# A change to a kernel

A Trainium2 kernel in Tile. Each change is traced through the code before it is run; then its result is given, and at the end why.

## The inputs

From the reference program:

~~~python
D_MODEL = 1024
BATCH = 1
SEQ = 1024
DEPTH = 1
D_MIX = 2 * D_MODEL
D_POOL = D_MIX // 2
D_MLSTM = D_MIX - D_POOL
POOL_WINDOWS = (2, 4, 8, 16)
N_POOL_GROUPS = len(POOL_WINDOWS)
POOL_GROUP_DIM = D_POOL // N_POOL_GROUPS
N_HEADS = 4
HEAD_DIM = D_MLSTM // N_HEADS
QKV_BLOCK = 4
N_QKV_BLOCKS = D_MLSTM // QKV_BLOCK
CONV_WIDTH = 5
CHUNK = 128
N_DIRS = 2
EPS = 1e-6
NEG_INF = -1e30
D_MIX_2 = D_MODEL
HEAD_DIM_2 = 64
W_A = D_MIX_2 // 4
W_B = D_MIX_2 // 4
W_C = D_MIX_2 - W_A - W_B
N_HEADS_A = W_A // HEAD_DIM_2
N_Q_HEADS = W_C // HEAD_DIM_2
GQA_GROUP = 4
N_KV_HEADS = N_Q_HEADS // GQA_GROUP
KV_W = N_KV_HEADS * HEAD_DIM_2
CONV_WIDTH_2 = 31
CONV_PAD = CONV_WIDTH_2 // 2
WINDOW = 128
BLOCK = 128
N_BUCKETS = 32
MAX_DISTANCE = 128
LN_EPS = 1e-5
NEG_INF_2 = -1e30
DEEPNORM_ALPHA = (2 * DEPTH) ** 0.25
DEEPNORM_BETA = (8 * DEPTH) ** -0.25
SPLITS = (W_A, W_A, W_A,
          W_B, W_B, W_B,
          W_C, KV_W, KV_W, W_C)
_drawn_inputs = setup_inputs
def setup_inputs(seed=0):
    out = dict(first_inputs(seed))
    for name, value in second_inputs(seed + 1).items():
        if name != "x":
            out[name + "_2"] = value
    return out
def setup_inputs(seed=0):
    import zlib
    import numpy as np
    out = dict(_drawn_inputs(seed))
    spreads = {}
    factors = {'conv_b': 3.953,
     'ln_in_b_2': 2.77,
     'gmlp_ln_g_2': 8.0,
     'gmlp_ln_b_2': 53.043,
     'b_spatial_2': 6.273,
     'conv_b_2': 8.0,
     'conv_ln_g_2': 8.0,
     'conv_ln_b_2': 39.963,
     'attn_sink_2': 64.0,
     'rel_bias_2': 5.475,
     'post_ln_b_2': 2.737}
    for name, (base, spread) in spreads.items():
        noise = np.random.default_rng([zlib.crc32(name.encode()), seed]).standard_normal(out[name].shape)
        drawn = base * np.exp(spread * noise) if base else spread * noise
        out[name] = __import__('jax').numpy.asarray(drawn.astype(out[name].dtype))
    for name, factor in factors.items():
        out[name] = (out[name] * factor).astype(out[name].dtype)
    return out
~~~

## The kernel

This version passes the check below. Parts that the changes do not touch are left out, as marked.

~~~python
import math
from contextlib import ExitStack
import numpy as np
import concourse.bass as bass
import concourse.tile as tile
from concourse import mybir
F32 = mybir.dt.float32
F32R = mybir.dt.float32r
BF16 = mybir.dt.bfloat16
AF = mybir.ActivationFunctionType
ALU = mybir.AluOpType
DRAM = bass.MemoryType.DRAM
PSUM = bass.MemoryType.PSUM
P = 128
S = 1024
NJ = S // P
D = 1024
KD = D // P
NH = 4
HD = 256
WINDOWS = (2, 4, 8, 16)
NB = 64 // 2
EPS = 1e-6
LN_EPS = 1e-5
BIG = 1e30
ALPHA = 2.0 ** 0.25
GELU_C = math.sqrt(2.0 / math.pi)
V_GIN, V_PSC, V_CB, V_MHW, V_SKIP, V_CW = 0, 8, 16, 24, 32, 40
V_CW2, V_CB2, V_CLG, V_CLB, V_BS, V_EDGE = 80, 142, 144, 146, 148, 152
NV = 212
class Net:
# ... lines 32 to 37 left out
    def pool(self, stack, name, side="left", bufs=1):
        return stack.enter_context(
            self.tc.tile_pool(name=name, bufs=bufs, side=side, reuse_waits="tile")
        )
    def t(self, pool, shape, tag, dt=F32, bufs=None):
        return pool.tile(shape, dt, tag=tag, name=self.name(tag), bufs=bufs)
    def bank(self, tag="b"):
        return self.ps.tile([P, 512], F32, tag=tag, name=self.name(tag))
    def load(self, dst, src):
        self.nc.sync.dma_start(dst, src)
    def split(self, src, hi, lo, lo_eng):
        self.nc.scalar.activation(hi, src, AF.Copy)
        lo_eng.tensor_tensor(lo, src, hi.bitcast(F32), ALU.subtract)
    def mm(self, *args, **kw):
        self.nc.tensor.matmul(*args, **kw)
    def tr(self, out, in_, n=P):
        self.nc.tensor.transpose(out, in_, self.ident[:n, :n])
    def weight(self, src, lo_eng=None):
        raw = self.t(self.ws, [P, KD, P], "raw")
        self.load(raw[:], src)
        hi = self.t(self.ws, [P, KD, P], "whi", F32R)
        lo = self.t(self.ws, [P, KD, P], "wlo", F32R)
        self.split(raw[:], hi[:], lo[:], lo_eng or self.nc.gpsimd)
        return hi, lo
# ... lines 62 to 78 stand in the diff
            out, in_, self.mhalf[:, 0:1].to_broadcast([P, n]), ALU.pow
        )
    def setup(self, stack):
# ... lines 82 to 91 left out
        self.vec = self.t(c, [P, NV], "vec")
# ... lines 93 to 95 left out
        self.hvec = self.t(c, [P, V_BS], "hvec")
        nc.vector.tensor_scalar(self.hvec[:], self.vec[:, 0:V_BS], 0.5, None, ALU.mult)
        d = self.dram
# ... lines 99 to 104 stand in the diff
        self.d_sk = d.tile([KD, P, S], F32, name="d_sk")
        self.d_m = d.tile([2, NJ, NH, P], F32, name="d_m")
        self.d_w = d.tile([2, NJ, NH, P], F32, name="d_w")
        self.d_dc = d.tile([2, NH, NJ], F32, name="d_dc")
        self.d_bias = d.tile([8, P, 512], F32, name="d_bias")
    def bias_rows(self):
        with ExitStack() as st:
            p = self.pool(st, "biasp")
            oh = self.t(p, [33, 512], "oh")
            self.load(oh[:], self.a["onehot"])
            rb = self.t(p, [33, 8], "rb")
            self.nc.vector.memset(rb[32:33, :], -BIG)
            self.load(rb[0:32, :], self.a["rel_bias"])
            b = self.bank()
            self.mm(b[0:8, :], rb[:], oh[:], start=True, stop=True)
            sb = self.t(p, [8, 512], "sb")
            self.nc.vector.tensor_copy(sb[:], b[0:8, :])
            self.load(self.d_bias[:], sb[:, None, :].to_broadcast([8, P, 512]))
# ... lines 123 to 152 left out
    def zgate(self, banks, out):
        nc = self.nc
        for h in range(2):
            sl = slice(h * 512, h * 512 + 512)
            nc.scalar.activation(out[:, sl], banks[h][:], AF.Tanh, scale=0.5)
            nc.vector.scalar_tensor_tensor(
                out[:, sl], out[:, sl], 1.0, banks[h][:], ALU.add, ALU.mult
            )
    def pool_branch(self, uhi, ulo, yhi, ylo):
        nc, a = self.nc, self.a
# ... lines 163 to 176 stand in the diff
                        nc.scalar.activation(
                            u[:, PADL + h * 512 : PADL + h * 512 + 512], banks[h][:], AF.Copy
# ... lines 179 to 185 stand in the diff
                        )
                        cur, step = nxt, step * 2
# ... lines 188 to 214 left out
                for i in range(2):
                    m = 2 * g + i
                    for h in range(2):
# ... lines 218 to 226 left out
                        nc.vector.scalar_tensor_tensor(
                            zz[i][:, sl], b[:], self.hvec[:, V_PSC + m : V_PSC + m + 1], zz[i][:, sl], ALU.mult, ALU.mult
                        )
                    self.split(zz[i][:], yhi[:, m, :], ylo[:, m, :], nc.vector)
# ... lines 231 to 240 stand in the diff
                    self.split(
                        raw[:], hi[:, :, q * P : (q + 1) * P], lo[:, :, q * P : (q + 1) * P], nc.gpsimd
# ... lines 243 to 259 left out
    def mx_branch(self, uhi, ulo, cT, sts, gacc):
        nc, a = self.nc, self.a
        with ExitStack() as st:
# ... lines 263 to 266 left out
            for i in range(KD):
# ... lines 268 to 327 left out
                if i % 2 == 1:
                    h = i // 2
                    for j0 in range(0, NJ, 4):
# ... lines 331 to 339 left out
                                    stop=k == 1,
                                )
# ... lines 342 to 352 stand in the diff
                wz = self.t(p, [P, S], "wz", bufs=2)
                nc.gpsimd.tensor_scalar(
                    wz[:], z[:], self.hvec[:, V_MHW + i : V_MHW + i + 1], 0.0, ALU.mult, ALU.add
                )
                self.load(self.d_wz[i], wz[:])
                nc.vector.scalar_tensor_tensor(
                    z[:], cT[:, i, :], self.hvec[:, V_SKIP + i : V_SKIP + i + 1], z[:], ALU.mult, ALU.mult
                )
                self.load(self.d_sk[i], z[:])
# ... lines 362 to 453 left out
    def ln_head_out(self, p, hs, j):
        nc = self.nc
        st6 = self.t(p, [P, NH, 6], "st6", bufs=2)
        mv = self.t(p, [P, NH, 2], "mv", bufs=2)
        for h in range(NH):
            nc.vector.bn_stats(st6[:, h, :], hs[:, j, h * HD : (h + 1) * HD])
            nc.vector.bn_aggr(mv[:, h, :], st6[:, h, :])
        rs = self.t(p, [P, NH], "rs", bufs=2)
# ... lines 462 to 476 stand in the diff
        self.load(wz[:], self.d_wz[:, :, tk].rearrange("k p t -> p k t"))
        sk = self.t(p, [P, KD, P], "skl", bufs=2)
        self.load(sk[:], self.d_sk[:, :, tk].rearrange("k p t -> p k t"))
        for q in range(2):
# ... lines 481 to 486 left out
            nc.vector.tensor_tensor(wq, b[:], wq, ALU.mult)
            nc.gpsimd.tensor_tensor(o, wq, sq, ALU.add)
# ... lines 489 to 499 stand in the diff
                    j = step if d == 0 else NJ - 1 - step
                    tk = slice(j * P, (j + 1) * P)
                    rcol = [d * 32 + h for h in range(NH)]
# ... lines 503 to 531 left out
                    if step < NJ - 1:
                        cn = self.t(p, [P, D], "cl", bufs=3)
# ... lines 534 to 541 stand in the diff
                        o = b[:, 0 : HD + 1]
                        self.mm(o, pt[:, h, :], vt[:, h, :], start=True, stop=step == 0)
# ... lines 544 to 556 left out
                        rd = self.t(p, [P, 1], "rd", bufs=8)
# ... lines 558 to 564 stand in the diff
                            for k in range(2):
                                sb = self.bank()
# ... lines 567 to 570 left out
                                else:
                                    x = (d * NH + h) * NJ + j
                                    nc.vector.scalar_tensor_tensor(
# ... lines 574 to 576 left out
                                        sb[:, 0 : HD + 1],
                                        ALU.mult,
# ... lines 579 to 585 stand in the diff
        st6 = self.t(p, [P, 2, 6], "ls6", bufs=2)
        mv = self.t(p, [P, 2], "lmv", bufs=2)
        for q in range(2):
            nc.vector.bn_stats(st6[:, q, :], x[:, q * 512 : (q + 1) * 512])
        nc.vector.bn_aggr(mv[:], st6[:].rearrange("p a b -> p (a b)"))
        ve = self.t(p, [P, 1], "lve", bufs=2)
        rs = self.t(p, [P, 1], "lrs", bufs=2)
        nc.vector.tensor_scalar(ve[:], mv[:, 1:2], eps, None, ALU.add)
        self.rsqrt(rs[:], ve[:], 1)
        nc.vector.tensor_scalar(x, x, mv[:, 0:1], rs[:], ALU.subtract, ALU.mult)
    def bcast_row(self, pool, r, tag):
        t = self.t(pool, [P, D], tag)
        self.load(t[:], self.a["rows"][r : r + 1, :].to_broadcast([P, D]))
        return t
    def out_m(self, hs, x2hi, x2lo):
        nc, a = self.nc, self.a
# ... lines 602 to 643 stand in the diff
                for q in range(2):
                    b = self.bank()
# ... lines 646 to 648 left out
                    nc.scalar.activation(x2hi[:, 4 * q : 4 * q + 4, tk], b3, AF.Copy)
# ... lines 650 to 796 stand in the diff
                b = self.bank()
# ... lines 798 to 812 left out
            for q in range(2):
                sl = slice(q * 512, q * 512 + 512)
                for i in range(2):
                    b = self.bank()
# ... lines 817 to 823 stand in the diff
                    )
# ... lines 825 to 831 stand in the diff
        with ExitStack() as st:
            p = self.pool(st, "spa")
            wsT = self.t(p, [P, 4, P], "wsT")
            self.load(wsT[:], a["w_sT"])
            lg = self.t(p, [P, HD], "lg")
# ... lines 837 to 843 stand in the diff
                for q in range(2):
                    raw = self.t(self.ws, [P, KD, P], "raw")
                    self.load(raw[:], a["w_in_2"][16 + 2 * c + q])
                    sl = slice(q * P, (q + 1) * P)
                    self.split(raw[:], hi[:, :, sl], lo[:, :, sl], nc.gpsimd)
                for j in range(NJ):
# ... lines 850 to 866 stand in the diff
                    nc.scalar.activation(t1[:], t1[:], AF.Tanh, scale=GELU_C)
                    nc.vector.scalar_tensor_tensor(o, t1[:], 1.0, z, ALU.add, ALU.mult)
                    if c == 1:
                        st6 = self.t(p, [P, 6], "as6", bufs=2)
                        mv = self.t(p, [P, 2], "amv", bufs=2)
# ... lines 872 to 876 left out
                        self.rsqrt(rs[:], ve[:], 1)
                        nc.vector.tensor_scalar(rs[:], rs[:], 0.5, None, ALU.mult)
# ... lines 879 to 891 stand in the diff
                self.mm(b[:], wsT[:, h, :], gv[:, :, es], start=True, stop=True)
                t = self.t(p, [P, NJ, 64], "st", bufs=2)
# ... lines 894 to 942 stand in the diff
        )
        self.ws = pools
# ... lines 945 to 951 stand in the diff
            ust = ExitStack()
            up = self.pool(ust, "up", side="right")
            uhi = self.t(up, [P, KD, S], "uhi", F32R)
            ulo = self.t(up, [P, KD, S], "ulo", F32R)
# ... lines 956 to 961 stand in the diff
                self.pool_branch(uhi, ulo, yhi, ylo)
# ... lines 963 to 966 left out
            with ExitStack() as st:
                self.wstream(st)
# ... lines 969 to 976 stand in the diff
            hs = self.t(hp, [P, NJ, D], "big")
            xst = ExitStack()
# ... lines 979 to 981 left out
            xp = self.pool(xst, "xp", side="right")
            x2hi = self.t(xp, [P, KD, S], "x2hi", F32R)
# ... lines 984 to 996 stand in the diff
    def arr(n):
# ... lines 998 to 1006 left out
    w2 = mt(arr("w_in_2")[0])
    order = list(range(12, 16)) + [16, 17] + list(range(18, 22)) + list(range(6, 12)) + list(range(0, 6))
# ... lines 1009 to 1028 left out
        right = w - 1 - left
# ... lines 1030 to 1032 left out
    cw = arr("conv_w")[0].reshape(5, KD, P).transpose(2, 1, 0).reshape(P, 40)
# ... lines 1034 to 1074 left out
~~~

## The check

Each version is built for the chip and then run in the instruction-level simulator with its race detector on. The run must end, and the outputs must be finite and agree with the reference within bounds. A version can fail by a data race, a semaphore race, a deadlock, NaN or inf, wrong values, a read of memory that it has not written, or a refusal by the build. The simulator fills memory that was never written with NaN and refuses most reads of bytes that still belong to an earlier tile. Tile gives a tile its slot at its first write; tiles of one tag take their slots in the order in which the code first writes them, while other ready work may be reordered; a deadlock over slots is found when the kernel is built.

## Change 1, to the kernel above

~~~diff
--- before.py
+++ after.py
@@ -62,17 +62,13 @@
     def proj_t(self, src, xhi, xlo, lo_eng=None):
         whi, wlo = self.weight(src, lo_eng)
         banks = [self.bank("pj"), self.bank("pj")]
-        for w, xs in ((whi, (xhi, xlo)), (wlo, (xhi,))):
-            for k in range(KD):
-                for x in xs:
-                    for h in range(2):
-                        self.mm(
-                            banks[h][:],
-                            w[:, k, :],
-                            x[:, k, h * 512 : (h + 1) * 512],
-                            start=(w is whi and x is xhi and k == 0),
-                            stop=(w is wlo and k == KD - 1),
-                        )
+        for h in range(2):
+            sl = slice(h * 512, (h + 1) * 512)
+            n = 0
+            for w, x in ((whi, xhi), (whi, xlo), (wlo, xhi)):
+                for k in range(KD):
+                    self.mm(banks[h][:], w[:, k, :], x[:, k, sl], start=n == 0, stop=n == 3 * KD - 1)
+                    n += 1
         return banks
     def rsqrt(self, out, in_, n):
         self.nc.gpsimd.tensor_tensor(
@@ -99,6 +95,7 @@
         self.d_h = d.tile([S, D], F32, name="d_h")
         self.d_x2 = d.tile([S, D], F32, name="d_x2")
         self.d_q = d.tile([KD, P, S], F32, name="d_q")
+        self.d_qq = d.tile([4, P, S], F32, name="d_qq")
         self.d_v = d.tile([NJ, P, D], F32, name="d_v")
         self.d_c = d.tile([NJ, P, D], F32, name="d_c")
         self.d_wz = d.tile([KD, P, S], F32, name="d_wz")
@@ -163,14 +160,15 @@
         PADL = 8
         with ExitStack() as st:
             p = self.pool(st, "poolb")
-            for g, w in enumerate(WINDOWS):
+            pu = self.pool(st, "poolu")
+            for g, w in reversed(list(enumerate(WINDOWS))):
                 left = (w - 1) // 2
                 right = w - 1 - left
                 phi = self.t(p, [P, 2, S], "phi", F32R, bufs=1)
                 plo = self.t(p, [P, 2, S], "plo", F32R, bufs=1)
                 for i in range(2):
                     banks = self.proj_t(a["w_in"][2 * g + i], uhi, ulo)
-                    u = self.t(p, [P, S + 16], "u", bufs=2)
+                    u = self.t(pu, [P, S + 16], "u", bufs=2)
                     nc.gpsimd.memset(u[:, 0:PADL], 0.0)
                     nc.gpsimd.memset(u[:, PADL + S :], 0.0)
                     for h in range(2):
@@ -179,7 +177,7 @@
                         )
                     cur, n, step = u, S + 16, 1
                     while step < w:
-                        nxt = self.t(p, [P, S + 16], "s", bufs=2)
+                        nxt = self.t(pu, [P, S + 16], "s", bufs=2)
                         n -= step
                         nc.vector.tensor_tensor(
                             nxt[:, 0:n], cur[:, 0:n], cur[:, step : step + n], ALU.add
@@ -231,10 +229,11 @@
     def out_pool(self, yhi, ylo):
         nc, a = self.nc, self.a
         with ExitStack() as st:
-            p = self.pool(st, "outp", side="right")
+            ab = [self.pool(st, f"outp{q}", side="right") for q in range(2)]
+            p = self.pool(st, "outx", side="right")
             for c in range(4):
-                hi = self.t(p, [P, KD, 256], "ohi", F32R, bufs=2)
-                lo = self.t(p, [P, KD, 256], "olo", F32R, bufs=2)
+                hi = self.t(ab[c % 2], [P, KD, 256], f"ohi{c % 2}", F32R)
+                lo = self.t(ab[c % 2], [P, KD, 256], f"olo{c % 2}", F32R)
                 for q in range(2):
                     raw = self.t(self.ws, [P, KD, P], "raw")
                     self.load(raw[:], a["w_out"][0, 2 * c + q])
@@ -342,11 +341,13 @@
                         nc.scalar.activation(
                             sts[:, j0 : j0 + 4, h, :], b[:].rearrange("p (j t) -> p j t", t=P), AF.Copy
                         )
-    def mz_branch(self, uhi, ulo, cT):
+    def mz_branch(self, uhi, ulo, cT, gacc, gsm):
         nc, a = self.nc, self.a
         with ExitStack() as st:
             p = self.pool(st, "mzp")
             for i in range(KD):
+                if i == 2:
+                    self.gates(gacc, gsm)
                 banks = self.proj_t(a["w_in"][24 + i], uhi, ulo)
                 z = self.t(p, [P, S], "mz", bufs=2)
                 self.zgate(banks, z)
@@ -462,15 +463,13 @@
         ve = self.t(p, [P, NH], "ve", bufs=2)
         nc.vector.tensor_scalar(ve[:], mv[:, :, 1], EPS, None, ALU.add)
         self.rsqrt(rs[:], ve[:], NH)
+        nb = self.t(p, [P, NH], "nb", bufs=2)
+        nc.vector.scalar_tensor_tensor(nb[:], mv[:, :, 0], -1.0, rs[:], ALU.mult, ALU.mult)
         hn = self.t(p, [P, D], "hn", bufs=2)
         for h in range(NH):
-            nc.vector.tensor_scalar(
-                hn[:, h * HD : (h + 1) * HD],
-                hs[:, j, h * HD : (h + 1) * HD],
-                mv[:, h, 0:1],
-                rs[:, h : h + 1],
-                ALU.subtract,
-                ALU.mult,
+            sl = slice(h * HD, (h + 1) * HD)
+            nc.scalar.activation(
+                hn[:, sl], hs[:, j, sl], AF.Identity, bias=nb[:, h : h + 1], scale=rs[:, h : h + 1]
             )
         tk = slice(j * P, (j + 1) * P)
         wz = self.t(p, [P, KD, P], "wzl", bufs=2)
@@ -489,11 +488,12 @@
     def mlstm(self, hs, sts):
         nc = self.nc
         with ExitStack() as st:
+            pb = self.pool(st, "mlsb", side="right")
             p = self.pool(st, "mls", side="right")
             C = {}
             for d in range(2):
                 for h in range(NH):
-                    C[d, h] = self.t(p, [P, 2, HD + 1], f"C{d}{h}")
+                    C[d, h] = self.t(pb, [P, 2, HD + 1], f"C{d}{h}")
             done = set()
             for step in range(NJ):
                 for d in range(2):
@@ -534,8 +534,8 @@
                         self.load(cn[:], self.d_c[j])
                         for h in range(NH):
                             sl = slice(h * HD, (h + 1) * HD)
-                            nc.vector.tensor_scalar(
-                                cn[:, sl], cn[:, sl], self.wsN[:, j, rcol[h] : rcol[h] + 1], None, ALU.mult
+                            nc.scalar.activation(
+                                cn[:, sl], cn[:, sl], AF.Copy, scale=self.wsN[:, j, rcol[h] : rcol[h] + 1]
                             )
                     for h in range(NH):
                         b = self.bank("pj")
@@ -558,7 +558,7 @@
                         nc.vector.reciprocal(rd[:], den[:])
                         hsl = hs[:, j, h * HD : (h + 1) * HD]
                         if j not in done:
-                            nc.vector.tensor_scalar(hsl, b[:, 0:HD], rd[:], None, ALU.mult)
+                            nc.scalar.activation(hsl, b[:, 0:HD], AF.Copy, scale=rd[:])
                         else:
                             nc.vector.scalar_tensor_tensor(hsl, b[:, 0:HD], rd[:], hsl, ALU.mult, ALU.add)
                         if step < NJ - 1:
@@ -579,7 +579,7 @@
                                         ALU.add,
                                     )
                     if j in done:
-                        self.ln_head_out(p, hs, j)
+                        self.ln_head_out(pb, hs, j)
                     done.add(j)
     def ln_full(self, p, x, eps):
         nc = self.nc
@@ -602,42 +602,46 @@
         with ExitStack() as st:
             p = self.pool(st, "wm")
             go, g2, b2 = (self.bcast_row(p, r, f"row{r}") for r in range(3))
-            his, los = [], []
-            for c in range(2):
-                hi = self.t(p, [P, KD, 512], f"mhi{c}", F32R)
-                lo = self.t(p, [P, KD, 512], f"mlo{c}", F32R)
+            hp = self.pool(st, "wmh")
+            pw = self.pool(st, "wmw")
+            w4 = self.pool(st, "wm4")
+            def weights(c):
+                hi = self.t(pw, [P, KD, 512], f"mhi{c}", F32R)
+                lo = self.t(pw, [P, KD, 512], f"mlo{c}", F32R)
                 for q in range(4):
-                    raw = self.t(p, [P, KD, P], "raw", bufs=2)
+                    raw = self.t(w4, [P, KD, P], "w4", bufs=4)
                     self.load(raw[:], a["w_out"][1, 4 * c + q])
                     sl = slice(q * P, (q + 1) * P)
                     self.split(raw[:], hi[:, :, sl], lo[:, :, sl], nc.gpsimd if q % 2 else nc.vector)
-                his.append(hi)
-                los.append(lo)
-            for j in (4, 3, 5, 2, 6, 1, 7, 0):
-                tk = slice(j * P, (j + 1) * P)
-                yh = self.t(p, [P, KD, P], "yh", F32R, bufs=1)
-                yl = self.t(p, [P, KD, P], "yl", F32R, bufs=1)
+                return hi, lo
+            def start(j):
+                yh = self.t(w4, [P, KD, P], "w4", F32R, bufs=4)
+                yl = self.t(w4, [P, KD, P], "w4", F32R, bufs=4)
                 y = hs[:, j, :].rearrange("p (k t) -> p k t", t=P)
                 self.split(y, yh[:], yl[:], nc.vector)
-                h = self.t(p, [P, D], "h", bufs=2)
-                self.load(h[:], self.d_h[tk, :])
-                for c in range(2):
-                    b = self.bank("pj")
-                    n = 0
+                h = self.t(hp, [P, D], "h", bufs=2)
+                self.load(h[:], self.d_h[j * P : (j + 1) * P, :])
+                return yh, yl, h
+            def half(c, yh, yl, h):
+                b = self.bank("pj")
+                n = 0
+                hi, lo = ws[c]
+                for yy, w in ((yh, hi), (yh, lo), (yl, hi)):
                     for k in range(KD):
-                        for yy, w in ((yh, his[c]), (yh, los[c]), (yl, his[c])):
-                            self.mm(b[:], yy[:, k, :], w[:, k, :], start=n == 0, stop=n == 3 * KD - 1)
-                            n += 1
-                    sl = slice(c * 512, c * 512 + 512)
-                    nc.vector.tensor_tensor(h[:, sl], h[:, sl], b[:], ALU.add)
-                junk = self.t(p, [P, D], "junk", BF16, bufs=1)
-                ss = self.t(p, [P, 1], "ss", bufs=2)
+                        self.mm(b[:], yy[:, k, :], w[:, k, :], start=n == 0, stop=n == 3 * KD - 1)
+                        n += 1
+                sl = slice(c * 512, c * 512 + 512)
+                nc.vector.tensor_tensor(h[:, sl], h[:, sl], b[:], ALU.add)
+            def finish(j, h):
+                tk = slice(j * P, (j + 1) * P)
+                junk = self.t(hp, [P, D], "junk", BF16, bufs=1)
+                ss = self.t(hp, [P, 1], "ss", bufs=2)
                 nc.scalar.activation(junk[:], h[:], AF.Square, accum_out=ss[:])
                 nc.vector.tensor_scalar(ss[:], ss[:], 1.0 / D, EPS, ALU.mult, ALU.add)
-                r = self.t(p, [P, 1], "r", bufs=2)
+                r = self.t(hp, [P, 1], "r", bufs=2)
                 self.rsqrt(r[:], ss[:], 1)
                 nc.vector.scalar_tensor_tensor(h[:], h[:], r[:], go[:], ALU.mult, ALU.mult)
-                self.ln_full(p, h[:], LN_EPS)
+                self.ln_full(hp, h[:], LN_EPS)
                 nc.gpsimd.tensor_tensor(h[:], h[:], g2[:], ALU.mult)
                 nc.gpsimd.tensor_tensor(h[:], h[:], b2[:], ALU.add)
                 self.load(self.d_x2[tk, :], h[:])
@@ -650,147 +654,64 @@
                     nc.vector.tensor_tensor(
                         x2lo[:, 4 * q : 4 * q + 4, tk], b3, x2hi[:, 4 * q : 4 * q + 4, tk].bitcast(F32), ALU.subtract
                     )
-    def attention(self, xhi, xlo, y2):
+            ws = [weights(0)]
+            order = (4, 3, 5, 2, 1, 0, 6, 7)
+            first = [start(j) for j in order[:2]]
+            for y in first:
+                half(0, *y)
+            ws.append(weights(1))
+            for j, y in zip(order, first):
+                half(1, *y)
+                finish(j, y[2])
+            for j in order[2:]:
+                y = start(j)
+                half(0, *y)
+                half(1, *y)
+                finish(j, y[2])
+    def background(self, gen):
+        self.bg = gen
+    def tick(self, n=None):
+        while self.bg is not None and (n is None or n > 0):
+            try:
+                next(self.bg)
+            except StopIteration:
+                self.bg = None
+            if n is not None:
+                n -= 1
+    def conf_front(self, p, xhi, xlo, acc):
         nc, a = self.nc, self.a
-        with ExitStack() as st:
-            p = self.pool(st, "att")
-            bias = self.t(p, [P, 8, 384], "bias")
-            d = self.d_bias[:]
-            self.load(
-                bias[:], bass.AP(tensor=d.tensor, offset=d.offset + 127, ap=[[511, P], [P * 512, 8], [1, 384]])
-            )
-            sink = self.t(p, [P, 8], "sink")
-            self.load(sink[:], a["sink"][None, :].to_broadcast([P, 8]))
-            kT = self.t(p, [P, 2, S], "kT")
-            banks = self.proj_t(a["w_in_2"][4], xhi, xlo)
+        yps = []
+        for i in range(2):
+            tb = self.t(p, [P, S], "tb", bufs=1)
+            banks = self.proj_t(a["w_in_2"][12 + i], xhi, xlo)
             for h in range(2):
-                sl = slice(h * 512, h * 512 + 512)
-                for kv in range(2):
-                    src = banks[h][kv * 64 : kv * 64 + 64, :]
-                    nc.scalar.activation(kT[0:64, kv, sl], src, AF.Copy)
-                    nc.vector.tensor_copy(kT[64:128, kv, sl], src)
-            vT = self.t(p, [P, S], "vT")
-            vn = self.t(p, [P, NJ, P], "vn")
-            banks = self.proj_t(a["w_in_2"][5], xhi, xlo)
+                nc.scalar.activation(tb[:, h * 512 : h * 512 + 512], banks[h][:], AF.Tanh, scale=0.5)
+            yp = self.t(p, [P, S + 30], f"yp{i}", bufs=1)
+            nc.gpsimd.memset(yp[:, 0:15], 0.0)
+            nc.gpsimd.memset(yp[:, S + 15 :], 0.0)
+            banks = self.proj_t(a["w_in_2"][10 + i], xhi, xlo)
             for h in range(2):
-                nc.scalar.activation(vT[:, h * 512 : h * 512 + 512], banks[h][:], AF.Copy)
-            for q in range(2):
-                b = self.bank()
-                for n in range(4):
-                    self.tr(b[:, n * P : (n + 1) * P], vT[:, (4 * q + n) * P : (4 * q + n + 1) * P])
-                nc.scalar.activation(vn[:, 4 * q : 4 * q + 4, :], b[:].rearrange("p (n c) -> p n c", c=P), AF.Copy)
-            qT = self.t(p, [P, 4, S], "qT")
-            sg = self.t(p, [P, 4, S], "sg")
-            for i in range(4):
-                banks = self.proj_t(a["w_in_2"][i], xhi, xlo)
-                for h in range(2):
-                    nc.scalar.activation(qT[:, i, h * 512 : h * 512 + 512], banks[h][:], AF.Copy, scale=0.125)
-            for i in range(4):
-                banks = self.proj_t(a["w_in_2"][6 + i], xhi, xlo)
-                self.zgate(banks, sg[:, i, :])
-            for n in range(NJ):
-                tq = slice(n * P, (n + 1) * P)
-                k0 = max(n - 1, 0) * P
-                k1 = min(n + 2, NJ) * P
-                nk = k1 - k0
-                bo = k0 - (n - 1) * P
-                mx = self.t(p, [P, 8], "mx", bufs=2)
-                sm = self.t(p, [P, 8], "sm", bufs=2)
-                nm = self.t(p, [P, 8], "nm", bufs=2)
-                sc = []
-                for h in range(8):
-                    b = self.bank("pj")
-                    pr = slice((h % 2) * 64, (h % 2) * 64 + 64)
-                    self.mm(b[:, 0:nk], qT[pr, h // 2, tq], kT[pr, h // 4, k0:k1], start=True, stop=True)
-                    s = self.t(p, [P, 384], "s", bufs=9)
-                    nc.vector.tensor_tensor_reduce(
-                        out=s[:, 0:nk],
-                        in0=b[:, 0:nk],
-                        in1=bias[:, h, bo : bo + nk],
-                        scale=1.0,
-                        scalar=-BIG,
-                        op0=ALU.add,
-                        op1=ALU.max,
-                        accum_out=mx[:, h : h + 1],
-                    )
-                    sc.append(s)
-                nc.vector.tensor_tensor(mx[:], mx[:], sink[:], ALU.max)
-                nc.vector.tensor_scalar(nm[:], mx[:], -1.0, None, ALU.mult)
-                es = self.t(p, [P, 8], "es", bufs=2)
-                nc.vector.tensor_tensor(es[:], sink[:], mx[:], ALU.subtract)
-                nc.scalar.activation(es[:], es[:], AF.Exp)
-                ob = self.bank()
-                for h in range(8):
-                    s = sc[h]
-                    nc.scalar.activation(
-                        s[:, 0:nk], s[:, 0:nk], AF.Exp, bias=nm[:, h : h + 1], accum_out=sm[:, h : h + 1]
-                    )
-                    b = self.bank()
-                    nb = nk // P
-                    for q in range(nb):
-                        self.tr(b[:, q * P : (q + 1) * P], s[:, q * P : (q + 1) * P])
-                    pT = self.t(p, [P, 384], "pT", bufs=3)
-                    if h % 2:
-                        nc.scalar.activation(pT[:, 0:nk], b[:, 0:nk], AF.Copy)
-                    else:
-                        nc.vector.tensor_copy(pT[:, 0:nk], b[:, 0:nk])
-                    kv = h // 4
-                    for q in range(nb):
-                        self.mm(
-                            ob[:, h * 64 : h * 64 + 64],
-                            pT[:, q * P : (q + 1) * P],
-                            vn[:, k0 // P + q, kv * 64 : kv * 64 + 64],
-                            start=q == 0,
-                            stop=q == nb - 1,
-                        )
-                nc.vector.tensor_tensor(sm[:], sm[:], es[:], ALU.add)
-                rd = self.t(p, [P, 8], "rd", bufs=2)
-                nc.vector.reciprocal(rd[:], sm[:])
-                nc.vector.tensor_scalar(rd[:], rd[:], 0.5, None, ALU.mult)
-                on = self.t(p, [P, 8, 64], "on", bufs=2)
-                nc.vector.tensor_tensor(
-                    on[:],
-                    ob[:].rearrange("p (h e) -> p h e", e=64),
-                    rd[:, :, None].to_broadcast([P, 8, 64]),
-                    ALU.mult,
+                nc.vector.scalar_tensor_tensor(
+                    yp[:, 15 + h * 512 : 527 + h * 512], tb[:, h * 512 : h * 512 + 512], 1.0, banks[h][:], ALU.add, ALU.mult
                 )
-                o2 = on[:].rearrange("p h e -> p (h e)")
-                b = self.bank()
-                for i in range(4):
-                    self.tr(b[:, i * P : (i + 1) * P], o2[:, i * P : (i + 1) * P])
-                nc.vector.tensor_tensor(
-                    y2[:, 4:8, tq], b[:].rearrange("p (i t) -> p i t", t=P), sg[:, :, tq], ALU.mult
-                )
-    def conformer(self, xhi, xlo, y2):
-        nc, a = self.nc, self.a
-        with ExitStack() as st:
-            p = self.pool(st, "conf")
-            acc = self.t(p, [P, 2, S], "acc")
-            bgt = self.t(p, [P, 2, S], "bgt")
+            yps.append(yp)
+        def conv():
             for i in range(2):
-                tb = self.t(p, [P, S], "tb", bufs=1)
-                banks = self.proj_t(a["w_in_2"][12 + i], xhi, xlo)
-                for h in range(2):
-                    nc.scalar.activation(tb[:, h * 512 : h * 512 + 512], banks[h][:], AF.Tanh, scale=0.5)
-                yp = self.t(p, [P, S + 30], "yp", bufs=1)
-                nc.gpsimd.memset(yp[:, 0:15], 0.0)
-                nc.gpsimd.memset(yp[:, S + 15 :], 0.0)
-                banks = self.proj_t(a["w_in_2"][10 + i], xhi, xlo)
-                for h in range(2):
-                    nc.vector.scalar_tensor_tensor(
-                        yp[:, 15 + h * 512 : 527 + h * 512], tb[:, h * 512 : h * 512 + 512], 1.0, banks[h][:], ALU.add, ALU.mult
-                    )
                 cw = V_CW2 + 31 * i
                 nc.vector.tensor_scalar(
-                    acc[:, i, :], yp[:, 0:S], self.hvec[:, cw : cw + 1], self.vec[:, V_CB2 + i : V_CB2 + i + 1], ALU.mult, ALU.add
+                    acc[:, i, :], yps[i][:, 0:S], self.hvec[:, cw : cw + 1], self.vec[:, V_CB2 + i : V_CB2 + i + 1], ALU.mult, ALU.add
                 )
+                yield
                 for k in range(1, 31):
                     nc.vector.scalar_tensor_tensor(
-                        acc[:, i, :], yp[:, k : k + S], self.hvec[:, cw + k : cw + k + 1], acc[:, i, :], ALU.mult, ALU.add
-                    )
-            for i in range(2):
-                banks = self.proj_t(a["w_in_2"][14 + i], xhi, xlo)
-                self.zgate(banks, bgt[:, i, :])
+                        acc[:, i, :], yps[i][:, k : k + S], self.hvec[:, cw + k : cw + k + 1], acc[:, i, :], ALU.mult, ALU.add
+                    )
+                    yield
+        self.background(conv())
+    def conf_back(self, acc, y2):
+        nc = self.nc
+        with ExitStack() as st:
+            p = self.pool(st, "conf")
             mv = self.t(p, [P, NJ, 2], "cmv")
             yn = self.t(p, [P, NJ, HD], "yn")
             for j in range(NJ):
@@ -817,7 +738,7 @@
                     for j in range(4):
                         self.tr(b[:, j * P : (j + 1) * P], yn[:, 4 * q + j, i * P : (i + 1) * P])
                     z = self.t(p, [P, 512], "cz", bufs=2)
-                    th = self.t(p, [P, 512], "cth", bufs=2)
+                    th = self.t(p, [P, 512], "cth", bufs=1)
                     gl, bl = V_CLG + i, V_CLB + i
                     nc.scalar.activation(
                         z[:], b[:], AF.Identity, scale=hg[:, gl : gl + 1], bias=hg[:, bl : bl + 1]
@@ -825,7 +746,7 @@
                     nc.scalar.activation(th[:], z[:], AF.Tanh)
                     nc.vector.scalar_tensor_tensor(z[:], th[:], 1.0, z[:], ALU.add, ALU.mult)
                     nc.vector.scalar_tensor_tensor(
-                        y2[:, 2 + i, sl], z[:], 0.5, bgt[:, i, sl], ALU.mult, ALU.mult
+                        y2[:, 2 + i, sl], z[:], 0.5, y2[:, 2 + i, sl], ALU.mult, ALU.mult
                     )
     def spatial(self, xhi, xlo, y2):
         nc, a = self.nc, self.a
@@ -837,7 +758,8 @@
             lb = self.t(p, [P, HD], "lb")
             self.load(lg[:], a["rows"][5:6, 0:HD].to_broadcast([P, HD]))
             self.load(lb[:], a["rows"][5:6, HD : 2 * HD].to_broadcast([P, HD]))
-            bufs = [self.t(p, [P, NJ, HD], f"ga{c}") for c in range(3)]
+            gu = self.t(p, [P, NJ, HD], "gu")
+            gv = self.t(p, [P, NJ, HD], "gv")
             for c in (1, 0, 2):
                 hi = self.t(p, [P, KD, HD], "ahi", F32R, bufs=1)
                 lo = self.t(p, [P, KD, HD], "alo", F32R, bufs=1)
@@ -850,17 +772,19 @@
                     tk = slice(j * P, (j + 1) * P)
                     b = self.bank("pj")
                     n = 0
-                    for k in range(KD):
-                        for x, w in ((xhi, hi), (xhi, lo), (xlo, hi)):
+                    for x, w in ((xhi, hi), (xhi, lo), (xlo, hi)):
+                        for k in range(KD):
                             self.mm(b[:, 0:HD], x[:, k, tk], w[:, k, :], start=n == 0, stop=n == 3 * KD - 1)
                             n += 1
-                    o = bufs[c][:, j, :]
                     z = b[:, 0:HD]
+                    t1 = self.t(p, [P, HD], "g1", bufs=3)
                     if c == 2:
-                        nc.scalar.activation(o, z, AF.Tanh, scale=0.5)
-                        nc.vector.scalar_tensor_tensor(o, o, 1.0, z, ALU.add, ALU.mult)
+                        nc.scalar.activation(t1[:], z, AF.Tanh, scale=0.5)
+                        nc.vector.scalar_tensor_tensor(t1[:], t1[:], 1.0, z, ALU.add, ALU.mult)
+                        nc.gpsimd.tensor_tensor(gu[:, j, :], gu[:, j, :], t1[:], ALU.mult)
+                        self.tick(1)
                         continue
-                    t1 = self.t(p, [P, HD], "g1", bufs=2)
+                    o = (gu, gv)[c][:, j, :]
                     nc.scalar.activation(t1[:], z, AF.Square)
                     nc.vector.tensor_scalar(t1[:], t1[:], 0.044715, 1.0, ALU.mult, ALU.add)
                     nc.vector.tensor_tensor(t1[:], t1[:], z, ALU.mult)
@@ -879,13 +803,7 @@
                         nc.vector.tensor_scalar(o, o, mv[:, 0:1], rs[:], ALU.subtract, ALU.mult)
                         nc.gpsimd.tensor_tensor(o, o, lg[:], ALU.mult)
                         nc.gpsimd.tensor_tensor(o, o, lb[:], ALU.add)
-            gu, gv, gg = bufs
-            nc.gpsimd.tensor_tensor(
-                gg[:].rearrange("p j c -> p (j c)"),
-                gg[:].rearrange("p j c -> p (j c)"),
-                gu[:].rearrange("p j c -> p (j c)"),
-                ALU.mult,
-            )
+                    self.tick(1)
             for h in range(4):
                 b = self.bank()
                 es = slice(h * 64, h * 64 + 64)
@@ -894,49 +812,176 @@
                 nc.vector.tensor_scalar(
                     t[:].rearrange("p j e -> p (j e)"), b[:], self.vec[:, V_BS + h : V_BS + h + 1], 0.25, ALU.add, ALU.mult
                 )
-                nc.vector.tensor_tensor(gg[:, :, es], t[:], gg[:, :, es], ALU.mult)
+                nc.vector.tensor_tensor(gu[:, :, es], t[:], gu[:, :, es], ALU.mult)
             for i in range(2):
                 for q in range(2):
                     b = self.bank()
                     for j in range(4):
-                        self.tr(b[:, j * P : (j + 1) * P], gg[:, 4 * q + j, i * P : (i + 1) * P])
+                        self.tr(b[:, j * P : (j + 1) * P], gu[:, 4 * q + j, i * P : (i + 1) * P])
                     nc.scalar.activation(y2[:, i, q * 512 : q * 512 + 512], b[:], AF.Copy)
-    def out_2(self, y2):
+    def att_proj(self, xhi, xlo, kh, kl, vn):
         nc, a = self.nc, self.a
         with ExitStack() as st:
-            p = self.pool(st, "w2", side="right")
-            his, los = [], []
+            p = self.pool(st, "attq")
+            banks = self.proj_t(a["w_in_2"][4], xhi, xlo)
+            for h in range(2):
+                sl = slice(h * 512, h * 512 + 512)
+                for kv in range(2):
+                    r = slice(kv * 64, kv * 64 + 64)
+                    o = slice(64 - kv * 64, 128 - kv * 64)
+                    nc.scalar.activation(kh[r, kv, sl], banks[h][r, :], AF.Copy)
+                    nc.vector.tensor_tensor(kl[r, kv, sl], banks[h][r, :], kh[r, kv, sl].bitcast(F32), ALU.subtract)
+                    nc.scalar.activation(kh[o, kv, sl], banks[h][r, :], AF.Copy)
+                    nc.vector.tensor_tensor(kl[o, kv, sl], banks[h][r, :], kh[r, kv, sl].bitcast(F32), ALU.subtract)
+            self.tick(4)
+            vT = self.t(p, [P, S], "qs", bufs=2)
+            banks = self.proj_t(a["w_in_2"][5], xhi, xlo)
+            for h in range(2):
+                nc.scalar.activation(vT[:, h * 512 : h * 512 + 512], banks[h][:], AF.Copy)
+            for q in range(2):
+                b = self.bank()
+                for n in range(4):
+                    self.tr(b[:, n * P : (n + 1) * P], vT[:, (4 * q + n) * P : (4 * q + n + 1) * P])
+                nc.scalar.activation(vn[:, 4 * q : 4 * q + 4, :], b[:].rearrange("p (n c) -> p n c", c=P), AF.Copy)
+            self.tick(5)
+            for i in range(4):
+                banks = self.proj_t(a["w_in_2"][i], xhi, xlo)
+                qT = self.t(p, [P, S], "qs", bufs=2)
+                for h in range(2):
+                    nc.scalar.activation(qT[:, h * 512 : h * 512 + 512], banks[h][:], AF.Copy, scale=0.125)
+                self.load(self.d_qq[i], qT[:])
+                self.tick(6)
+    def att_block(self, p, n, bias, sink, kh, kl, vn, y2):
+        nc = self.nc
+        tq = slice(n * P, (n + 1) * P)
+        k0 = max(n - 1, 0) * P
+        k1 = min(n + 2, NJ) * P
+        nk = k1 - k0
+        nb = nk // P
+        bo = k0 - (n - 1) * P
+        ql = self.t(p, [P, 4, P], "ql", bufs=2)
+        self.load(ql[:], self.d_qq[:, :, tq].rearrange("i p t -> p i t"))
+        qe = self.t(p, [P, 4, P], "qe", F32R, bufs=2)
+        qo = self.t(p, [P, 4, P], "qo", F32R, bufs=2)
+        lo, up = slice(0, 64), slice(64, 128)
+        nc.scalar.activation(qe[lo], ql[lo], AF.Copy)
+        nc.scalar.activation(qo[up], ql[up], AF.Copy)
+        nc.vector.tensor_tensor(qe[up], ql[lo], qe[lo].bitcast(F32), ALU.subtract)
+        nc.vector.tensor_tensor(qo[lo], ql[up], qo[up].bitcast(F32), ALU.subtract)
+        mx = self.t(p, [P, 8], "mx", bufs=2)
+        sm = self.t(p, [P, 8], "sm", bufs=2)
+        nm = self.t(p, [P, 8], "nm", bufs=2)
+        es = self.t(p, [P, 8], "es", bufs=2)
+        rd = self.t(p, [P, 8], "rd", bufs=2)
+        ob = self.bank("pj")
+        for g in range(2):
+            gs = slice(4 * g, 4 * g + 4)
+            sc = []
+            for h in range(4 * g, 4 * g + 4):
+                b = self.bank()
+                st, hr = (qe, lo) if h % 2 == 0 else (qo, up)
+                self.mm(b[:, 0:nk], st[:, h // 2, :], kh[:, g, k0:k1], start=True, stop=False)
+                self.mm(b[:, 0:nk], st[hr, h // 2, :], kl[hr, g, k0:k1], start=False, stop=True)
+                s = self.t(p, [P, 384], "s", bufs=6)
+                nc.vector.tensor_tensor_reduce(
+                    out=s[:, 0:nk],
+                    in0=b[:, 0:nk],
+                    in1=bias[:, h, bo : bo + nk],
+                    scale=1.0,
+                    scalar=-BIG,
+                    op0=ALU.add,
+                    op1=ALU.max,
+                    accum_out=mx[:, h : h + 1],
+                )
+                sc.append(s)
+            nc.vector.tensor_tensor(mx[:, gs], mx[:, gs], sink[:, gs], ALU.max)
+            nc.vector.tensor_scalar(nm[:, gs], mx[:, gs], -1.0, None, ALU.mult)
+            nc.vector.tensor_tensor(es[:, gs], sink[:, gs], mx[:, gs], ALU.subtract)
+            nc.scalar.activation(es[:, gs], es[:, gs], AF.Exp)
+            for h in range(4 * g, 4 * g + 4):
+                s = sc[h - 4 * g]
+                nc.scalar.activation(
+                    s[:, 0:nk], s[:, 0:nk], AF.Exp, bias=nm[:, h : h + 1], accum_out=sm[:, h : h + 1]
+                )
+                b = self.bank()
+                for q in range(nb):
+                    self.tr(b[:, q * P : (q + 1) * P], s[:, q * P : (q + 1) * P])
+                pT = self.t(p, [P, 384], "pT", bufs=3)
+                if h % 2:
+                    nc.scalar.activation(pT[:, 0:nk], b[:, 0:nk], AF.Copy)
+                else:
+                    nc.vector.tensor_copy(pT[:, 0:nk], b[:, 0:nk])
+                for q in range(nb):
+                    self.mm(
+                        ob[:, h * 64 : h * 64 + 64],
+                        pT[:, q * P : (q + 1) * P],
+                        vn[:, k0 // P + q, g * 64 : g * 64 + 64],
+                        start=q == 0,
+                        stop=q == nb - 1,
+                    )
+        nc.vector.tensor_tensor(sm[:], sm[:], es[:], ALU.add)
+        nc.vector.reciprocal(rd[:], sm[:])
+        nc.vector.tensor_scalar(rd[:], rd[:], 0.5, None, ALU.mult)
+        on = self.t(p, [P, 8, 64], "on", bufs=2)
+        nc.vector.tensor_tensor(
+            on[:], ob[:].rearrange("p (h e) -> p h e", e=64), rd[:, :, None].to_broadcast([P, 8, 64]), ALU.mult
+        )
+        o2 = on[:].rearrange("p h e -> p (h e)")
+        b = self.bank()
+        for i in range(4):
+            self.tr(b[:, i * P : (i + 1) * P], o2[:, i * P : (i + 1) * P])
+        nc.vector.tensor_tensor(
+            y2[:, 4:8, tq], b[:].rearrange("p (i t) -> p i t", t=P), y2[:, 4:8, tq], ALU.mult
+        )
+    def att_out(self, kh, kl, vn, y2):
+        nc, a = self.nc, self.a
+        with ExitStack() as st:
+            p = self.pool(st, "att")
+            bias = self.t(p, [P, 8, 384], "bias")
+            d = self.d_bias[:]
+            self.load(
+                bias[:], bass.AP(tensor=d.tensor, offset=d.offset + 127, ap=[[511, P], [P * 512, 8], [1, 384]])
+            )
+            sink = self.t(p, [P, 8], "sink")
+            self.load(sink[:], a["sink"][None, :].to_broadcast([P, 8]))
+            r = self.pool(st, "w2", side="right")
+            ws = []
             for c in range(2):
-                hi = self.t(p, [P, KD, 512], f"fhi{c}", F32R)
-                lo = self.t(p, [P, KD, 512], f"flo{c}", F32R)
+                hi = self.t(r, [P, KD, 512], f"fhi{c}", F32R)
+                lo = self.t(r, [P, KD, 512], f"flo{c}", F32R)
                 for q in range(4):
-                    raw = self.t(self.ws, [P, KD, P], "raw")
+                    raw = self.t(r, [P, KD, P], "w4", bufs=4)
                     self.load(raw[:], a["w_out_2"][4 * c + q])
                     sl = slice(q * P, (q + 1) * P)
-                    self.split(raw[:], hi[:, :, sl], lo[:, :, sl], nc.gpsimd if q % 2 else nc.vector)
-                his.append(hi)
-                los.append(lo)
-            pg, pb = self.bcast_row(p, 3, "row3"), self.bcast_row(p, 4, "row4")
-            for j in range(NJ):
+                    self.split(raw[:], hi[:, :, sl], lo[:, :, sl], nc.gpsimd)
+                ws.append((hi, lo))
+            pg, pb = self.bcast_row(r, 3, "row3"), self.bcast_row(r, 4, "row4")
+            def out(j):
                 tk = slice(j * P, (j + 1) * P)
-                yh = self.t(p, [P, KD, P], "yh", F32R, bufs=2)
-                yl = self.t(p, [P, KD, P], "yl", F32R, bufs=2)
-                self.split(y2[:, :, tk], yh[:], yl[:], nc.vector)
-                x = self.t(p, [P, D], "x2l", bufs=3)
+                yh = self.t(r, [P, KD, P], "w4", F32R, bufs=4)
+                yl = self.t(r, [P, KD, P], "w4", F32R, bufs=4)
+                self.split(y2[:, :, tk], yh[:], yl[:], nc.gpsimd)
+                x = self.t(r, [P, D], "x2l", bufs=2)
                 self.load(x[:], self.d_x2[tk, :])
                 for c in range(2):
                     b = self.bank("pj")
                     n = 0
-                    for k in range(KD):
-                        for yy, w in ((yh, his[c]), (yh, los[c]), (yl, his[c])):
+                    hi, lo = ws[c]
+                    for yy, w in ((yh, hi), (yh, lo), (yl, hi)):
+                        for k in range(KD):
                             self.mm(b[:], yy[:, k, :], w[:, k, :], start=n == 0, stop=n == 3 * KD - 1)
                             n += 1
                     sl = slice(c * 512, c * 512 + 512)
                     nc.vector.scalar_tensor_tensor(x[:, sl], x[:, sl], ALPHA, b[:], ALU.mult, ALU.add)
-                self.ln_full(p, x[:], LN_EPS)
+                self.ln_full(r, x[:], LN_EPS)
                 nc.vector.tensor_tensor(x[:], x[:], pg[:], ALU.mult)
                 nc.gpsimd.tensor_tensor(x[:], x[:], pb[:], ALU.add)
                 self.load(self.out[tk, :], x[:])
+            for n in range(NJ):
+                self.att_block(p, n, bias, sink, kh, kl, vn, y2)
+                if n > 0:
+                    out(n - 1)
+            out(NJ - 1)
     def wstream(self, stack):
         pools = stack.enter_context(
             self.tc.tile_pool(name=self.name("ws"), bufs=2, side="left", reuse_waits="tile")
@@ -945,7 +990,6 @@
     def build(self):
         with ExitStack() as top:
             self.setup(top)
-            self.bias_rows()
             gsm_st = ExitStack()
             gsm = self.pool(gsm_st, "gsm")
             gacc = self.t(gsm, [P, NJ, 16], "gacc")
@@ -956,6 +1000,7 @@
             with ExitStack() as st:
                 self.wstream(st)
                 self.front(uhi, ulo)
+                self.bias_rows()
                 yp = self.pool(st, "yp")
                 yhi = self.t(yp, [P, KD, S], "yhi", F32R)
                 ylo = self.t(yp, [P, KD, S], "ylo", F32R)
@@ -969,8 +1014,7 @@
                 cp = self.pool(st, "cp")
                 cT = self.t(cp, [P, KD, S], "cT")
                 self.mx_branch(uhi, ulo, cT, sts, gacc)
-                self.gates(gacc, gsm)
-                self.mz_branch(uhi, ulo, cT)
+                self.mz_branch(uhi, ulo, cT, gacc, gsm)
             ust.close()
             hst = ExitStack()
             hp = self.pool(hst, "hp", side="right")
@@ -984,13 +1028,26 @@
             x2lo = self.t(xp, [P, KD, S], "x2lo", F32R)
             self.out_m(hs, x2hi, x2lo)
             y2 = self.t(hp, [P, KD, S], "big")
-            with ExitStack() as st:
-                self.wstream(st)
-                self.attention(x2hi, x2lo, y2)
-                self.conformer(x2hi, x2lo, y2)
-                self.spatial(x2hi, x2lo, y2)
+            with ExitStack() as keep:
+                kp = self.pool(keep, "attk")
+                kh = self.t(kp, [P, 2, S], "kh", F32R)
+                kl = self.t(kp, [P, 2, S], "kl", F32R)
+                vn = self.t(kp, [P, NJ, P], "vn")
+                with ExitStack() as st:
+                    cf = self.pool(st, "confa")
+                    acc = self.t(cf, [P, 2, S], "acc")
+                    self.wstream(st)
+                    self.conf_front(cf, x2hi, x2lo, acc)
+                    self.spatial(x2hi, x2lo, y2)
+                    self.att_proj(x2hi, x2lo, kh, kl, vn)
+                    self.tick()
+                    for i in range(2):
+                        self.zgate(self.proj_t(self.a["w_in_2"][14 + i], x2hi, x2lo), y2[:, 2 + i, :])
+                    self.conf_back(acc, y2)
+                    for i in range(4):
+                        self.zgate(self.proj_t(self.a["w_in_2"][6 + i], x2hi, x2lo), y2[:, 4 + i, :])
                 xst.close()
-                self.out_2(y2)
+                self.att_out(kh, kl, vn, y2)
             hst.close()
 def _layout(i):
     f = np.float32
~~~

### Trace

1. The hunks in order.
- `proj_t`: loops become h, then (w, x), then k. Tag `pj`.
- `setup`: DRAM `d_qq` [4,P,S].
- `pool_branch`: groups reversed; `u`, `s` move to pool `poolu`.
- `out_pool`: hi and lo go to two pools, tags `ohi0/1`, `olo0/1`.
- `mz_branch`: `gates` is called at i == 2.
- `ln_head_out`: normalisation on ScalarE with bias `nb`.
- `mlstm`: pool `mlsb`; scalings on ScalarE.
- `out_m`: pools `wmh`, `wmw`, `wm4`; weight pieces and yh/yl share tag `w4`, bufs=4; `weights`, `start`, `half`, `finish` interleaved.
- `conf_front`, `conf_back`, `tick`: convolution traced by a generator.
- `spatial`: `gu`, `gv` only, three `g1`, ticks.
- `att_proj`, `att_block`, `att_out`: kh/kl/qe/qo split operands, query through `d_qq`, `w4` again.
- `build`: new order and nesting.

2. `proj_t`. For h=0, n runs 0..23: (whi,xhi) k=0..7, (whi,xlo), (wlo,xhi). `start=n == 0` is the first, `stop=n == 3 * KD - 1` is n=23. The count restarts for h=1 in the other bank. The same three products as before land in each bank; only the summation order differs. Closed by those flags.

3. `pool_branch`. Does reversing change a result? Each g uses `2 * g + i` for weights and m for outputs, with no carry between groups. For w=16, steps 1,2,4,8 give four `s` tiles on two slots, each reading only its predecessor. Closed. In `out_pool`, c=0 and 2 share pool 0, c=1 and 3 share pool 1: two in flight, as with bufs=2.

4. `mz_branch`. Is something from `gates` needed earlier? The printed `mz_branch` lines read z, cT and hvec only. `mlstm` runs after. The body of `gates` is not shown, so its banks and tags cannot be checked; the call is complete in trace order before `mlstm` reads `wsN`.

5. `ln_head_out`. Identity gives rs*x + nb, nb = -mean*rs, equal to (x-mean)*rs. `nb` is written before use; ScalarE takes [P,1] scale and bias. In `mlstm`, Copy with a pointer scale from `wsN` or `rd` reads SBUF or PSUM and writes SBUF, which ScalarE may do. Values hold.

6. `out_m`, the `w4` tag, four slots of 4096 B. The calls run by hand:
- `ws = [weights(0)]`: four raw tiles R0..R3, each loaded, then split into `mhi0`/`mlo0`. Each is released after its two split instructions.
- `first = [start(j) for j in order[:2]]`: j=4 writes yh4, yl4; j=3 writes yh3, yl3. These take the four slots as R0..R3 leave them. All four slots are now occupied.
- `half(0, *y)` twice reads yh and yl against `mhi0`/`mlo0`. That can finish.
- `ws.append(weights(1))`: the first new raw, R4, is loaded into tag `w4`. It is the ninth tile of the tag and needs a free slot.

7. Can any of yh4, yl4, yh3, yl3 be released by then? Their readers include `half(1, *y)` in `for j, y in zip(order, first)`. With c=1 it runs `for yy, w in ((yh, hi), (yh, lo), (yl, hi))`, so both yh and yl are read for both j. The release of a tile depends on all its accessors, so none of the four frees before its c=1 matmuls.

8. Can those matmuls run without R4? They take `hi, lo = ws[c]`, which are `mhi1`, `mlo1`. Columns 0:128 of both are written by the split of R4, 128:256 by R5, and so on. The c=1 matmul moves `w[:, k, :]`, all 512 columns, so it needs R4..R7 split. R4's load waits for a slot held by yh4; yh4's release waits for a matmul reading `mhi1`; `mhi1` waits for R4. The cycle is closed.

9. Might reordering break it? Tiles of one tag are first written in code order, so R4 cannot precede yh4; and the c=1 matmuls read R4's product through `mhi1`, a data dependency no scheduler can drop. Could `mhi1` live elsewhere with other data? It is a tag of pool `wmw` with its own slot, written only by these splits. Would F32 against F32R give separate slots? Slots are shared by tag and both forms are 4096 B. The `pj` banks do not help either. No schedule escapes.

10. `att_out` for the same tag: eight raws first, each released by its splits, then yh/yl per j, all released by that `out(j)`. No raw follows, so no cycle there.

11. Operands of attention. kv=0 puts rows 0:64 in both halves of kh; kv=1 sends rows 64:128 to both. qe holds high parts in 0:64 and low parts in 64:128; the full matmul with kh gives (high+low)·kh, and the 64-row matmul adds high·kl. qo mirrors it. `d_qq` is written by `att_proj` before the block loads. Arithmetic closes.

12. Background. `self.bg` is set in `conf_front` before the first tick. The convolution has 31 yields for each of two channels; `self.tick()` drains it before `conf_back` reads acc and before `cf` closes. y2[:, 2+i] and y2[:, 4:8] are written by `zgate` before their in-place products. Closed.

13. Space. In `out_m`, the weights remain 65536 B, `w4` 16384 B replaces two raws plus yh/yl of the same total, and h, junk and rows are unchanged: no growth. In the `spatial` phase: y2 32768, x2hi/x2lo 65536, attk 20480, confa 8192+4096+2·4216=20720, ws 24576, spa 2048+1024+1024+4·8192+3072+4096=44032; sum 208112 B plus small tiles and constants, against about 212992 B. The Trainium skill (SBUF — State Buffer) gives about 208 KiB usable. Some 4880 B remain for constants, whose full list is left out, so a refusal is possible but not shown.

14. Weighing: the `w4` cycle in `out_m` is certain on every schedule and is found when the kernel is built. The tight sum in `spatial` is only a possibility and ranks below it. The forecast is a deadlock over slots.

Verdict before the run: it deadlocks (chance of passing: 3 in 100).

### Result

The version deadlocked.

~~~text
DeadlockException: Deadlock detected!
Tile h_1103_6188 (needed by I-6189, InstDMACopy from kernel.py::47) is waiting for a slot of tag 'h' of pool 'wmh' (bufs=2); all of that tag's slots are held by h_1069_5986, h_1072_5992.
Tile w4_1077_6048 (needed by I-6049, InstDMACopy from kernel.py::47) is waiting for a slot of tag 'w4' of pool 'wm4' (bufs=4); all of that tag's slots are held by w4_1067_5982, w4_1068_5983, w4_1070_5988, w4_1071_5989.
If the tiles on a line above must be live at the same time, raise bufs= for their tag or give some of them another tag.
  line 1128, in kernel: with tile.TileContext(nc) as tc:
~~~

## Trying a fix

Steps 6 to 8 found this: `w4_1077` is R4, and holders `w4_1067`, `w4_1068`, `w4_1070`, `w4_1071` are yh4, yl4, yh3, yl3. The `h` line follows: `h_1069`, `h_1072` await the same `c=1` sums. Repair: one slot beyond those four; both early starts stay.

~~~diff
--- before.py
+++ after.py
@@ -610,5 +610,5 @@
                 lo = self.t(pw, [P, KD, 512], f"mlo{c}", F32R)
                 for q in range(4):
-                    raw = self.t(w4, [P, KD, P], "w4", bufs=4)
+                    raw = self.t(w4, [P, KD, P], "w4", bufs=5)
                     self.load(raw[:], a["w_out"][1, 4 * c + q])
                     sl = slice(q * P, (q + 1) * P)
@@ -616,6 +616,6 @@
                 return hi, lo
             def start(j):
-                yh = self.t(w4, [P, KD, P], "w4", F32R, bufs=4)
-                yl = self.t(w4, [P, KD, P], "w4", F32R, bufs=4)
+                yh = self.t(w4, [P, KD, P], "w4", F32R, bufs=5)
+                yl = self.t(w4, [P, KD, P], "w4", F32R, bufs=5)
                 y = hs[:, j, :].rearrange("p (k t) -> p k t", t=P)
                 self.split(y, yh[:], yl[:], nc.vector)
~~~

R4 to R7 pass one by one through the fifth slot, each freed by its two splits, so `mhi1` and `mlo1` fill and the `c=1` matmuls release the rest. The printed large tiles of `out_m` rise to 206848 B, equal to those of the old passing `attention` phase and below the 208112 B of `spatial`. Small tiles, a refusal there, or a fault in the left-out lines remain the risk. Chance of passing: 80 in 100.

The patched version passed the check.

The run confirms that a fifth `w4` slot clears the stall and that `out_m` and `spatial` fit; the patched version was not run on a chip. The patch cures the fault and keeps both early starts. It gives up 4096 B per partition, and the raws of `weights(1)` share one slot while yh and yl of j=4 and j=3 are live. In `att_out` every raw comes before the first yh, so nothing there needs mending.

## Why change 1 failed

Tiles of one tag are first written in code order, and a tile keeps its slot until its last reader is done. A tag therefore needs at least one slot more than the number of live tiles whose last readers depend, directly or through other work, on the next tile of the tag or on a later one. The order of first writes comes from the check's description, the held slots from the message.

Before the change the raws had a tag of their own, and both weight halves were written before the first yh.

On a chip. The build stops while the instructions are being ordered, so no program exists and nothing reaches a chip.

The trace in hindsight. The forecast was right, and steps 6 to 8 decided it. Step 4 rested on the left-out body of `gates`, and step 13 on left-out constants. The pass of the patched version settles both doubts for this check: the `spatial` sum of 208112 B, which the repair does not touch, fits. The trace did not name the stalled `h` tag, which follows from the same cycle. Step 4 was wrong that the printed `mz_branch` lines read `z`, `cT` and `hvec` only: the `proj_t` call there also reads `uhi`, `ulo` and a block of `w_in`.

To carry over. When a change lets tiles of different uses share one tag, such as prefetched operands and weight staging tiles, count the tiles still live when the next tile of the tag is first written. If they fill every slot, check whether the last readers of each need, directly or through other work, that tile or a later one of the tag. If all of them do, no slot can come free.
